# A change to a kernel

A Trainium2 kernel in raw Bass. Each change is traced through the code before it is run; then its result is given, and at the end why.

## The inputs

From the reference program:

~~~python
D_MODEL = 1024
BATCH = 1
SEQ = 512
DEPTH = 2
HEAD_DIM = 64
ATTN_HEADS = 8
ATTN_KV_HEADS = 2
ATTN_GROUP = ATTN_HEADS // ATTN_KV_HEADS
WINDOW = 128
ATTN_BLOCK = 128
ROPE_THETA = 10000.0
RET_HEADS = 4
RET_DK = 64
RET_DV = 64
RET_CHUNK = 128
GLA_HEADS = 4
GLA_DK = 32
GLA_DV = 64
GLA_CHUNK = 64
GLA_GATE_RANK = 16
GLA_GATE_NORMALIZER = 16.0
EPS = 1e-6
ATTN_W = ATTN_HEADS * HEAD_DIM
RET_W = RET_HEADS * RET_DV
GLA_W = GLA_HEADS * GLA_DV
D_MIX = ATTN_W + RET_W + GLA_W
IN_SIZES = (
    ATTN_HEADS * HEAD_DIM, ATTN_KV_HEADS * HEAD_DIM, ATTN_KV_HEADS * HEAD_DIM, ATTN_W,
    RET_HEADS * RET_DK, RET_HEADS * RET_DK, RET_HEADS * RET_DV, RET_W,
    GLA_HEADS * GLA_DK, GLA_HEADS * GLA_DK, GLA_HEADS * GLA_DV, GLA_W,
    GLA_GATE_RANK,
)
D_IN = sum(IN_SIZES)
IN_SPLITS = [int(s) for s in np.cumsum(IN_SIZES)[:-1]]
Q_BLOCK = 128
LN_EPS = 1e-5
RMS_EPS = 1e-5
N_BUCKETS = 32
MAX_DISTANCE = 2048
N_BIAS_COLS = 16
A_HEADS = 4
A_QK = 64
A_V = 128
D_V = 64
def setup_inputs(seed=0):
    out = dict(first_inputs(seed))
    for name, value in second_inputs(seed + 1).items():
        if name != "x":
            out[name + "_2"] = value
    return out
def setup_inputs(seed=0):
    import zlib
    import numpy as np
    out = dict(_drawn_inputs(seed))
    spreads = {}
    factors = {'pre_norm_gain': 3.238,
     'post_norm_gain': 5.763,
     'attn_sinks': 8.0,
     'gla_gate_b': 8.0,
     'gla_norm_gain': 7.901,
     'ev_lambda_2': 3.077,
     'ev_subln_2': 8.0,
     'od_cmp_pe_2': 7.821,
     'od_q_norm_2': 8.0,
     'od_kv_norm_2': 8.0,
     'ffn_conv_b_2': 8.0}
    for name, (base, spread) in spreads.items():
        noise = np.random.default_rng([zlib.crc32(name.encode()), seed]).standard_normal(out[name].shape)
        drawn = base * np.exp(spread * noise) if base else spread * noise
        out[name] = jnp.asarray(drawn.astype(out[name].dtype))
    for name, factor in factors.items():
        out[name] = (out[name] * factor).astype(out[name].dtype)
    return out
~~~

## The kernel

This version passes the check below. Parts that the changes do not touch are left out, as marked.

~~~python
from contextlib import ExitStack
import numpy as np
import concourse.bass as bass
from concourse import mybir
F32 = mybir.dt.float32
F32R = mybir.dt.float32r
I32 = mybir.dt.int32
ACT = mybir.ActivationFunctionType
ALU = mybir.AluOpType
AX = mybir.AxisListType
P = 128
T = 512
# ... lines 13 to 80 left out
class Side:
    def __init__(self):
        self.given, self.taken, self.last = {}, {}, None
        self.job = self.seg = self.turn = self.group = self.sq = self.step = 0
# ... lines 85 to 88 left out
        self.last = (sem, self.given[id(sem)])
        return sem
    def after(self, sem, n=1):
# ... lines 92 to 100 left out
def build(nc, io, cst, out, stop=None):
    ctx = ExitStack()
    with ctx:
# ... lines 104 to 114 left out
        S = sb("S", [2, WIDEST])
# ... lines 116 to 126 left out
        for halves, at in ((WHI, 0), (WLO, 2 * TILE)):
# ... lines 128 to 147 left out
        PS = ctx.enter_context(nc.psum_tensor("PS", [P, 8, T], F32))
# ... lines 149 to 189 left out
        GATES = SMALL[:, 860:956]
# ... lines 191 to 245 left out
        at_scores, at_scaled, at_exp, at_probs, at_turned, at_turn_free, at_values, at_mixed = (
# ... lines 247 to 288 left out
        def turned_halves(jobs, cos, sin):
            return [dict(j, how="halves", then=lambda of: dict(kind="N", chunks=[], of=of, cos=cos, sin=sin, by="dve", how="turn"))
# ... lines 291 to 321 left out
        def first_jobs(l):
# ... lines 323 to 330 left out
            jobs += [quarters(w, 3072, 16, z(GAT), [x[:, k, :].bitcast(F32) for x in (HI, LO) for k in range(KD)],
                              how="gates", l=l)]
# ... lines 333 to 351 left out
        CQT, SK, WK, SV, WV, CQ, CKV, KR, QN, QR, KN, MV, CK, CV = 0, 4, 6, 8, 9, 10, 13, 15, 16, 20, 22, 26, 30, 32
        def odd_jobs():
# ... lines 354 to 360 left out
            gates = quarters(w, 1280, 32, z(QN), raw, how="copy")
            gates_turned = dict(kind="V", chunks=[], of=gates, by="act", how="sigmoid", to=GATES)
# ... lines 363 to 371 left out
            got = [ck, cv, cqt[0], cqt[1], windows, cqt[2], cq[0], cmp[0], cq[1], cmp[1], cq[2], cmp[2], ckv[0], cmp[3],
                   ckv[1], cmp[4], sk, cmp[5], sums[0], sums[1], wk, keys, cqt[3], stacked, normed, sv, turned, gates, wv,
# ... lines 374 to 411 left out
        def unit(groups, turns, values, dst, scale, joint=False, diff=False, gates=None, late=False):
            c, side, at = 0, any(g["side"] for g in groups), 0
            for g in groups:
                g["c"], c = c, c + g["n"]
            n_main = sum(not g["side"] for g in groups)
# ... lines 417 to 419 left out
            else:
                for g in groups:
                    for a in range(2):
                        softmaxes.append((a, g["c"], g["n"], a if g["side"] else 2 * side + n_main * a + at))
                    at += not g["side"]
            return dict(groups=groups, turns=turns, values=values, dst=dst, scale=scale, joint=joint, diff=diff, gates=gates,
                        late=late, width=c, side=side, n_main=n_main, softmaxes=softmaxes)
        def group(q, k, n, bias, side=False):
            return dict(q=q, k=k, n=n, bias=bias, side=side)
# ... lines 429 to 448 left out
        def even_units():
            got = []
            for h0 in (0, 2):
                for b in UNIT_BLOCKS:
                    n = (b + 1) * B
                    bias = back(BFULL4[:, h0:h0 + 2, :], b * B + 127, n)
                    groups = [group([[half(QA + 2 * m + h0 // 2, h, b * B, B)] for h in range(2)],
                                    [[half(KA + 2 * m + h0 // 2, h, 0, n)] for h in range(2)], n, bias) for m in range(2)]
                    turns = fours([(a, kb * B, B) for kb in range(b + 1) for a in range(2)])
                    values = [(a, ztok(VA + h0 + a, kb, 0, P)) for kb in range(b + 1) for a in range(2)]
                    got.append(unit(groups, turns, values, H[:, h0:h0 + 2, b * B:b * B + B], 64 ** -0.5, diff=True))
            for t in range(2):
                for b in UNIT_BLOCKS:
                    groups, turns, values, c = [], [], [], 0
                    for br, view in ((0, BWIN), (1, BD4), (2, BD16)):
                        k0 = max(0, b - 1) if br == 0 else 0
                        n = (b + 1 - k0) * B
                        groups.append(group([[half(BQ + 2 * br + t, h, b * B, B)] for h in range(2)],
                                            [[half(BK + 2 * br + t, h, k0 * B, n)] for h in range(2)],
                                            n, back(view[:, 2 * t:2 * t + 2, :], (b - k0) * B + 127, n), side=br == 0))
                        for kb in range(k0, b + 1):
                            for a in range(2):
                                turns.append((a, c + (kb - k0) * B, B))
                                values.append((a, ztok(BV + 2 * br + t, kb, 64 * a, 64)))
                        c += n
                    got.append(unit(groups, fours(turns), values, H[:, 4 + t, b * B:b * B + B], 64 ** -0.5, joint=True))
            return got
        def odd_units():
            got = []
            for t in range(4):
                g = t // 2
                for b in UNIT_BLOCKS:
                    n = (b + 1) * B
                    q = [[half(CQT + t, h, b * B, B)] for h in range(2)]
                    rows = [slice(64 * a, 64 * a + 64) for a in range(2)]
                    groups = [group(Z[:, CQT + t, b * B:b * B + B], KCB[:, 62 * g:62 * g + 62], 31,
                                    back(BFULL8[:, 2 * t:2 * t + 2, :], B * b + 480, 31, 16), side=True)]
                    bias = back(BFULL8[:, 2 * t:2 * t + 2, :], B * b + 511, n)
                    groups += [group(q, [[Z[r, kt + (g + a) % 2, 0:n]] for a, r in enumerate(rows)], n, bias) for kt in (SK, WK)]
                    values = [(a, VC[:, g, :]) for a in range(2)]
                    turns = []
                    for br, vt in ((0, SV), (1, WV)):
                        for kb in range(b + 1):
                            for a in range(2):
                                turns.append((a, 31 + br * n + kb * B, B))
                                values.append((a, ztok(vt, kb, 64 * g, 64)))
                    gates = [GATES[:, b * 24 + br * 8 + 2 * t:b * 24 + br * 8 + 2 * t + 2] for br in range(3)]
                    got.append(unit(groups, [[(a, 0, 31) for a in range(2)]] + fours(turns), values,
                                    H[:, t, b * B:b * B + B], 64 ** -0.5, gates=gates, late=b == 0))
            for t in range(4):
                for b in UNIT_BLOCKS:
                    n = (b + 1) * B
                    r0 = [32 * ((2 * t + a) % 4) for a in range(2)]
                    q = [[half(QN + t, a, b * B, B), Z[r0[a]:r0[a] + 32, QR + t // 2, b * B:b * B + B]] for a in range(2)]
                    k = [[half(KN + t, a, 0, n), Z[r0[a]:r0[a] + 32, KR, 0:n]] for a in range(2)]
                    bias = back(CAUSAL, b * B + 127, n).unsqueeze(1).broadcast_to([P, 2, n])
                    turns = fours([(a, kb * B, B) for kb in range(b + 1) for a in range(2)])
                    values = [(a, ztok(MV + t, kb, 64 * a, 64)) for kb in range(b + 1) for a in range(2)]
                    got.append(unit([group(q, k, n, bias)], turns, values, H[:, 4 + t, b * B:b * B + B], 96 ** -0.5))
            return got
        LOWS_AT = {True: {17: (0, 1, 2, 3, 4)},
                   False: {22: (0,), 23: (1,), 24: (2,), 25: (3,), 28: (4,), 32: (5,), 33: (6,)}}
        HIGHS_AT = {True: {18: (0, 1), 19: (2, 3, 4)},
                    False: {21: (0,), 22: (1,), 23: (2,), 24: (3,), 26: (4,), 30: (5,), 34: (6,)}}
        UNITS = {"even_mix": even_units(), "odd_mix": odd_units()}
        OWNER, TURN_BANK = [], []
        def turns_collected(at):
            return max((n + 1 for n in range(at) if TURN_BANK[n] == TURN_BANK[at]), default=0)
        def count_units():
            n_unit = n_score = n_scaled = n_exp = n_prob = n_value = 0
            mains, sides = [], []
            for u in UNITS["even_mix"] + UNITS["odd_mix"]:
                u["n"], n_unit = n_unit, n_unit + 1
                for g in u["groups"]:
                    seen = sides if g["side"] else mains
                    g["free"] = (seen[-1] if seen else 0) if g["side"] else (seen[-2] if len(seen) > 1 else 0)
                    g["bank"] = 4 if g["side"] else 2 * (len(mains) % 2)
                    n_score, n_scaled = n_score + 2, n_scaled + 2
                    g["ready"], g["count"] = n_score, n_scaled
                    seen.append(n_scaled)
                n_exp += len(u["softmaxes"])
                n_prob += len(u["softmaxes"]) if not u["diff"] else 4
                n_value += 2
                u["exps"], u["probs"], u["done"] = n_exp, n_prob, n_value
                u["maxima"] = [n_scaled - 1 + a for a in range(2)] if u["joint"] else \
                    [g["count"] - 1 + a for g in u["groups"] for a in range(2)]
# ... lines 535 to 542 stand in the diff
            places = {4 * pair + i for i in range(4)}
            return max(n for n, u in enumerate(units) if any((u["place"] + i) % 10 in places for i in range(len(u["turns"]))))
        stages = [("mod", 0)]
        for l in range(LAYERS):
            stages += [(s, l) for s in ("prenorm", "proj", "mix", "out")][0 if l else 1:]
        stages += [("even_in", 0), ("even_mix", 0), ("even_out", 0), ("up", 0), ("down", 0),
                   ("odd_in", 0), ("odd_up", 0), ("odd_mix", 0), ("odd_out", 0), ("up", 1), ("down", 1)]
        if stop:
            stages = stages[:stages.index(stop) + 1]
        else:
            stages += [("store", 0)]
        def jobs_of(s, l):
            plans = {"mix": lambda: mod_steps(l), "proj": lambda: first_jobs(l),
                     "out": lambda: out_jobs(io["w_out"][l], 8, "copy"), "even_in": even_jobs,
                     "even_out": lambda: out_jobs(io["ev_w_out_2"][0], 6, "res"),
                     "odd_in": odd_jobs, "odd_up": mla_jobs,
                     "odd_out": lambda: out_jobs(io["od_w_out_2"][0], 8, "res"),
                     "up": lambda: up_jobs(l), "down": lambda: down_jobs(l)}
            return plans[s]() if s in plans else []
        N_HI = sum(len(inputs_of(s)) for s, _ in stages if s != "store")
        LINEAR = ("proj", "out", "even_in", "even_out", "up", "down", "odd_in", "odd_up", "odd_out")
        BANKS = {"mod": len(VECTORS) + KD + len(HOT_CUTS), "mix": 4}
        IDLE = {"mod": 5, "prenorm": 6, "out": 7, "even_out": 7, "down": 7, "odd_out": 7, "odd_in": 3}
        HEADS_OF = {("up", 0): 0, ("odd_in", 0): 1, ("up", 1): 2, ("store", 0): 3}
        TAILS = ("out", "even_out", "down", "odd_out")
        HOLDS = ("proj", "even_in", "odd_up")
        N_CENTRED, LAG = 4, 3
        THREE = [("even_in", 0), ("up", 0), ("odd_in", 0), ("up", 1)]
        BEFORE_THREE = [stages[n - 1] for n in range(1, len(stages)) if stages[n] in THREE]
        def squares_before(s, l):
            n = {"mod": KD, "mix": 4, "even_mix": 4, "odd_in": 5}
            return sum(KD if t in TAILS or (t, m) == ("prenorm", 1) else n.get(t, 0)
                       for t, m in stages[:stages.index((s, l))])
        def used_before(s, l):
            return sum(KD - 2 for t, _ in stages[:stages.index((s, l))] if t in TAILS + ("mod",))
        def reused(base, k):
            return base + max(1, k - 2)
        GROUPS = [[(4, 1, 0), (2, 0, 16)], [(2, 1, 16)]]
        GROUP_STEPS = [[(2, 2, 2, 3, 4, 3), (3, 2, 3)], [(2, 2, 2, 2, 0, 0), (0, 0, 0)]]
        def group_count(l, g):
            return sum(len(x) for x in GROUPS[:l]) + g + 1
        def steps_through(l, g):
            return KD + 3 + sum(len(mod_steps(x)) for x in range(l)) + sum(sum(x) for x in GROUP_STEPS[l][:g + 1])
        def split_chunks():
            c, landed, n_jobs, n_used, got = 0, [0] * SLOTS, 0, 0, []
            turn, freed = 0, [None, None, None]
            for s, l in stages:
                n_jobs += BANKS.get(s, 0)
                first = len(got)
                for j in jobs_of(s, l):
                    for i, parts in enumerate(j["chunks"]):
                        landed[c % SLOTS] += 16 * len(parts)
                        if j["kind"] == "F":
                            last = i == len(j["chunks"]) - 1
                            n_used += not last
                            done = (acc_ready, n_jobs + 1) if last else (w_used, n_used)
                            third = (s, l) in THREE and len(got) == first + 1
                            pair, turn = (2, turn) if third else (turn, 1 - turn)
                            got.append((RING[:, c % SLOTS, 0:parts[0][2], :], (loaded[c % SLOTS], landed[c % SLOTS]), c,
                                        pair, freed[pair]))
                            freed[pair] = done
                        c += 1
                    n_jobs += j["kind"] not in ("M", "N")
            return got
        N_CONST = [0]
        BIAS_IN = {"even_mix": 16 * 4, "odd_in": 16 * 6, "odd_up": 16 * 6, "odd_mix": 16 * 7}
        C_IN = 16 * 3
        ROWS_IN = 16 * sum(len(g) for g in VECTORS[1:])
        block = ctx.enter_context(nc.Block())
        @block.gpsimd
        def _(pool):
            n_const = [0]
            def load(dst, src):
                n_const[0] += 1
                pool.dma_start(dst, src).then_inc(const_in, 16)
            pool.dma_start(HOT, cst["onehot"]).then_inc(hot_in, 16)
            pool.dma_start(TABLE[0:32, :], io["rel_bias_2"]).then_inc(hot_in, 16)
            pool.wait_ge(pe_met, 1)
            pool.wait_ge(dve_met, 1)
            with nc.allow_non_contiguous_dma(reason="small operands, a feature to a partition"):
# ... lines 623 to 679 left out
        def _(pe):
# ... lines 681 to 749 left out
                    bank = begin(j["by"])
                    m = j.get("m", P)
                    if "back" in j:
                        pe.wait_ge(*freed[me.job - 1 - j["back"]])
                    if j["kind"] == "R":
                        ins = mm(bank, j["rot"], j["of"]["dst"], start=True, stop=True)
                    elif j["kind"] == "Q":
                        for i in range(j["n"]):
                            pe.wait_ge(sq_ready, n_sq + j["first"] + i + 1)
                            ins = mm(bank, j["ones"], NORM_SQ[:, j["first"] + i, :], start=(i == 0), stop=(i == j["n"] - 1))
                    elif j["kind"] == "A":
                        ins = mm(bank, STACK, j["of"]["dst"], start=True, stop=True)
                    elif j["kind"] == "V" and j["of"]["kind"] == "G":
                        for b in range(NB):
                            ins = mm(bank[:, b * 24:b * 24 + 24], j["of"]["dst"][:, b * B:b * B + B], STACK[:, 0:24],
                                     start=True, stop=True)
                    elif j["kind"] == "V":
                        tile, m = j["of"]["dst"], j["of"].get("m", P)
                        for b in range(NB):
                            ins = nc.tensor.transpose(bank[:, b * m:b * m + m], tile[:, b * B:b * B + B], IDN[0:m, 0:m])
                    elif j["kind"] == "F":
                        k, total = 0, sum(parts[0][2] for parts in j["chunks"])
                        for parts in j["chunks"]:
                            nk, i2 = parts[0][2], pairs[at_split[0]]
                            landed[at_chunk[0] % SLOTS] += 16 * len(parts)
                            at_chunk[0] += 1
                            at_split[0] += 1
                            pe.wait_ge(w_split, at_split[0])
                            for i in range(nk):
                                if meet and j is jobs[0] and k == NF - 4:
                                    pe.wait_ge(act_met, meet)
                                    pe.wait_ge(dve_met, meet)
                                if n_taken < n_inputs and (k >= n_taken or j["src"] is not src):
                                    n = 1 if j["src"] is src else n_inputs - n_taken
                                    pe.wait_ge(lo_ready, me.after(lo_ready, n))
                                    n_taken += n
                                ins = products(bank, i2, i, k, k == total - 1, j["src"])
                                k += 1
                            if k < total:
                                ins.then_inc(me.signals(w_used), 1)
                    elif j["kind"] == "G":
                        w, nk = slot(j["chunks"][0])
                        if s == "odd_in":
                            pe.wait_ge(x_shifted, 2 * KD)
                        n = len(j["reads"])
                        for k0 in range(0, n, 4):
                            for q in range(4):
                                ins = mm(bank[32 * q:32 * q + m, :], w[:, (k0 + q) % nk, 0:m], j["reads"][k0 + q],
                                         start=(k0 == 0), stop=(k0 == n - 4))
                    elif j["kind"] == "C":
                        if j["kv"] == 0 and j["h"] == 0:
                            pe.wait_ge(cmp_ready, me.after(cmp_ready))
                        for a, parts in enumerate(j["chunks"]):
                            w, nk = slot(parts)
                            for i in range(nk):
                                k = 8 * a + i
                                ins = mm(bank[:, 0:62], w[:, i, :], CMPIN[:, j["kv"], k, :], start=(k == 0), stop=(k == 15))
                    elif j["kv"] == 0:
                        w, nk = slot(j["chunks"][0])
                        for i in range(2):
                            ins = mm(bank[:, 0:62], w[:, i, :], H1[:, i, :], start=(i == 0), stop=(i == 1))
                    else:
                        w, nk = slot(j["chunks"][0])
                        for g in range(2):
                            for i in range(2):
                                ins = mm(bank[0:31, g * 64:g * 64 + 64], H1[:, i, 31 * g:31 * g + 31], w[:, i, 0:64],
                                         start=(i == 0), stop=(i == 1))
                    done(ins)
            def head_sums(ones, n, squares, of):
                for i in range(n):
                    bank = begin("act")
                    pe.wait_ge(sq_ready, squares + i + 1)
                    done(mm(bank, ones, of[:, i, :], start=True, stop=True))
            def attention(units):
                def scores(u, g):
                    if g["free"]:
                        pe.wait_ge(at_scaled, g["free"])
                    if u["gates"] and g["side"]:
                        mm(PS[:, g["bank"], 0:2 * g["n"]], g["q"], g["k"], start=True, stop=True).then_inc(at_scores, 2)
                        return
# ... lines 830 to 836 stand in the diff
                    if i == 0:
                        pe.wait_ge(at_probs, u["probs"])
                    at = u["turn"] + i
                    if turns_collected(at):
                        pe.wait_ge(at_turn_free, turns_collected(at))
                    buf = SE[u["n"] % 4]
                    for x, (a, c, w) in enumerate(u["turns"][i]):
                        c += a * u["width"]
                        ins = nc.tensor.transpose(PS[0:w, TURN_BANK[at], x * B:x * B + B], buf[:, c:c + w], IDN)
                    ins.then_inc(at_turned, 1)
                def values(u):
                    pe.wait_ge(at_turn_free, u["turned"])
                    if u["n"]:
                        pe.wait_ge(at_mixed, u["n"])
                    blocks = [(ET_SLOTS[(u["place"] + i) % 10][0:w, x, :]) for i, four in enumerate(u["turns"])
                              for x, (a, c, w) in enumerate(four)]
                    last = len(blocks) - 2
                    for a in range(2) if u["diff"] else [None]:
                        for i, ((b, v), probs) in enumerate(zip(u["values"], blocks)):
                            if a is not None and b != a:
                                continue
                            out = PS[:, 7, b * B:b * B + B] if u["diff"] else PS[64 * b:64 * b + 64, 7, 0:B]
                            ins = mm(out, v, probs, start=(i < 2), stop=(i >= last))
                            if i >= last:
                                ins.then_inc(at_values, 1)
                def head_sums():
                    pe.wait_ge(at_scaled, units[-1]["groups"][-1]["count"])
                    for k in range(4):
                        pe.wait_ge(sq_ready, n_sq + k + 1)
                        ins = mm(PS[32 * k:32 * k + 32, 0, :], ONES_128[:, 0:32], SQ4[:, k, :], start=True, stop=True)
                    ins.then_inc(sub_sums, 1)
                def head_rstd():
                    pe.wait_ge(sub_rstd, 1)
                    for k in range(4):
                        r = slice(32 * k, 32 * k + 32)
                        ins = mm(PS[:, k, :], ONES_128[r, :], RSUB[r, :], start=True, stop=True)
                    ins.then_inc(sub_spread, 1)
                even = units is UNITS["even_mix"]
                n = len(units)
                for i in range(-1, n + 4):
                    turns = range(len(units[i - 3]["turns"])) if 0 <= i - 3 < n else []
                    groups = units[i + 1]["groups"] if i + 1 < n else []
                    for x in range(max(len(turns), len(groups))):
                        if x < len(turns):
                            turn(units[i - 3], x)
                        if x < len(groups):
                            scores(units[i + 1], groups[x])
                    if 0 <= i - 4 < n:
                        values(units[i - 4])
                    if even and i == 16:
                        head_sums()
                    if even and i == 17:
                        head_rstd()
            def swa_lane(l):
                todo, n0 = swa_pairs(), 16 * l
                def scores(i):
                    u = todo[i]
                    for a in range(2):
                        if n0 + i:
                            pe.wait_ge(swa_scaled, 2 * (n0 + i) - 1 + a)
                        mm(PS[:, a, 0:u["n"]], u["q"][a], u["k"][a], start=True, stop=True).then_inc(swa_scores, 1)
                def turn(i):
                    nb = todo[i]["n"] // B
                    pe.wait_ge(swa_probs, 2 * (n0 + i + 1))
                    if n0 + i:
                        pe.wait_ge(swa_turn_free, n0 + i)
                    for a in range(2):
                        for c in range(nb):
                            ins = nc.tensor.transpose(PS[:, 4, (a * nb + c) * B:(a * nb + c + 1) * B],
                                                      pair_e(i % 3, a, 2 * B)[:, c * B:c * B + B], IDN)
                    ins.then_inc(swa_turned, 1)
                def values(i):
                    u = todo[i]
                    nb = u["n"] // B
                    pe.wait_ge(swa_turn_free, n0 + i + 1)
                    if n0 + i:
                        pe.wait_ge(swa_mixed, n0 + i)
                    for c in range(nb):
                        for a in range(2):
                            ins = mm(PS[64 * a:64 * a + 64, 5, 0:B], u["values"][c], PAIR_ET[:, i % 3, a, c, :],
# ... lines 917 to 921 left out
                for i in range(MIX_SLOTS):
                    if i + 1 < len(todo):
                        scores(i + 1)
                    if 0 <= i - 1 < len(todo):
                        turn(i - 1)
# ... lines 927 to 1108 left out
            for n_met, (s, l) in enumerate(stages, 1):
# ... lines 1110 to 1171 left out
                elif s in ("even_mix", "odd_mix"):
                    attention(UNITS[s])
# ... lines 1174 to 1200 left out
        def _(act):
# ... lines 1202 to 1253 left out
            def linear(jobs, l, tail=None, late=None, hold=False, early=False, three=False, to_three=False, loads=None):
                n, upto = 0, at_split[0] + sum(len(j["chunks"]) for j in jobs if j["kind"] == "F") if hold else len(chunks)
                weights(at_split[0] + 1)
                for i, j in enumerate(jobs):
# ... lines 1258 to 1305 left out
                    elif how == "gates":
# ... lines 1307 to 1360 left out
            def attention(units):
# ... lines 1362 to 1368 left out
                def collect(u, i):
                    four, at, ring = u["turns"][i], u["turn"] + i, u["ring"] + i
# ... lines 1371 to 1374 left out
                    fn(ET_SLOTS[(u["place"] + i) % 10][0:w, 0:len(four), :],
                        PS[0:w, TURN_BANK[at], 0:len(four) * B].rearrange("p (x q) -> p x q", x=len(four)), ACT.Copy) \
# ... lines 1377 to 1393 left out
                n, even = len(units), units is UNITS["even_mix"]
                for i in range(n + 5):
# ... lines 1396 to 1400 left out
                    turns = range(len(units[i - 3]["turns"])) if 0 <= i - 3 < n else []
                    for x in range(max(len(exps), len(turns))):
                        if x < len(exps):
                            exp(units[i - 1], x)
                        if x < len(turns):
# ... lines 1406 to 1562 left out
            for n_met, (s, l) in enumerate(stages, 1):
# ... lines 1564 to 1624 left out
                elif s in ("even_mix", "odd_mix"):
                    if s == "odd_mix":
                        act.preload_act_table(ACT.Exp)
                    attention(UNITS[s])
# ... lines 1629 to 1664 left out
        def _(dve):
# ... lines 1666 to 1732 left out
                for k in range(KD + 1):
                    if k < KD:
                        if k >= N_CENTRED:
                            centred(k)
                        dve.wait_ge(*me.last)
                        stt(X[:, k, :], X[:, k, :], LNG[:, n, k:k + 1], RS, ALU.mult, ALU.mult) \
                            .then_inc(me.signals(normed), 1)
                    if k == 2 and n < 3:
                        weights(at_split[0] + 3)
                    if k and n < 3:
                        low(k - 1, X[:, k - 1, :], LNB[:, n, k - 1:k])
            n_lo, at_split, chunks = [0], [0], split_chunks()
            def weights(upto):
                while n_lo[0] < min(upto, len(chunks)):
                    raw, i2 = chunks[n_lo[0]][0], chunks[n_lo[0]][3]
                    nk = raw.shape[1]
                    n_lo[0] += 1
                    dve.wait_ge(w_hi, n_lo[0])
                    tt(WLO[i2][:, 0:nk, :], raw, WHI[i2][:, 0:nk, :], ALU.subtract).then_inc(me.signals(w_split), 1)
            def linear(jobs, l, tail=None, hold=False, three=False, to_three=False):
                n, upto = 0, at_split[0] + sum(len(j["chunks"]) for j in jobs if j["kind"] == "F") if hold else len(chunks)
                weights(at_split[0] + 1)
                for i, j in enumerate(jobs):
                    for _ in j["chunks"] if j["kind"] == "F" else []:
                        at_split[0] += 1
                        m = at_split[0]
                        if m < len(chunks) and chunks[m][2] - chunks[m - 1][2] <= SLOTS:
                            weights(min(m + 1, upto))
                    if three and i == 1:
                        weights(at_split[0] + 2)
                    if tail is not None and j["kind"] == "F" and j["n"] >= 2:
                        squared(j["n"], tail)
                    if to_three and j["n"] == KD - 1:
                        weights(at_split[0] + 2)
                    if j["kind"] == "N":
                        {"turn": turned_by_halves, "windows": windows, "norms": norms}[j["how"]](j)
                        continue
                    if j["by"] != "dve":
                        me.emptied_by(j["by"])
                        j["evicted"] = me.emptied["act"]
                        if j["how"] == "conv":
                            dve.wait_ge(acc_free_act, me.emptied["act"])
                            g, c, a = GPAD[:, n % 2, :], CONVED[:, n % 2, :], j["j"]
                            tap = [CONVW[:, l, i, a:a + 1] for i in range(3)] + [CONVB[:, l, a:a + 1]]
                            dve.wait_ge(*me.last)
                            ts(c, g[:, 2:T + 2], tap[2], tap[3], ALU.mult, ALU.add).then_inc(me.signals(dve_step), 1)
                            dve.wait_ge(*me.last)
                            stt(c, g[:, 1:T + 1], tap[1], c, ALU.mult, ALU.add).then_inc(me.signals(dve_step), 1)
                            dve.wait_ge(*me.last)
                            stt(c, g[:, 0:T], tap[0], c, ALU.mult, ALU.add).then_inc(me.signals(conv_ready), 1)
                        continue
                    if j["kind"] == "R":
                        rope(j)
                    elif j["how"] == "gate":
                        bank = take()
                        dve.wait_ge(gelu_ready, me.after(gelu_ready))
                        dve.wait_ge(*me.last)
                        tt(HIDDEN[:, n, :], bank, GELUED[:, n % 2, :], ALU.mult).then_inc(me.signals(dve_step), 1)
                        tt(PRODUCT, bank, GELUED[:, n % 2, :], ALU.mult).then_inc(me.signals(acc_free_dve), 1)
                        dve.wait_ge(*me.last)
                        tt(HIDDEN[:, NF + n, :], PRODUCT, HIDDEN[:, n, :], ALU.subtract).then_inc(me.signals(dve_step), 1)
                        n += 1
                    elif j["how"] == "res":
                        bank = take()
                        dve.wait_ge(*me.last)
                        stt(j["dst"], j["dst"], ALPHA, bank, ALU.mult, ALU.add).then_inc(me.signals(acc_free_dve), 1)
                        if j["n"] == 1:
                            dve.wait_ge(*me.last)
                            tt(XSUM, X[:, 0, :], X[:, 1, :], ALU.add).then_inc(me.signals(dve_step), 1)
                        elif 1 < j["n"] < KD - 1:
                            dve.wait_ge(*me.last)
                            tt(XSUM, XSUM, j["dst"], ALU.add).then_inc(me.signals(dve_step), 1)
            def attention(units):
                def scaled(u):
                    if u["n"] >= 4:
                        dve.wait_ge(at_turned, every[u["n"] - 4]["turned"])
                    buf, nmax = SE[u["n"] % 4][:, 0:2 * u["width"]].rearrange("p (a t) -> p a t", a=2), UNIT_MAX[u["n"] % 2]
                    if u["n"] >= 2:
                        dve.wait_ge(at_exp, every[u["n"] - 2]["exps"])
                    for n, g in enumerate(u["groups"]):
# ... lines 1813 to 1821 stand in the diff
                                first = nmax[:, at:at + 1]
                            nc.vector.tensor_tensor_reduce(buf[:, a, g["c"]:g["c"] + g["n"]], score, g["bias"][:, a, :], -u["scale"],
                                                           first, ALU.add, ALU.min, nmax[:, at:at + 1]).then_inc(at_scaled, 1)
                def normalise(u):
                    buf, den, rden = SE[u["n"] % 4], UNIT_DEN[u["n"] % 3], UNIT_RDEN[u["n"] % 2]
                    dve.wait_ge(at_exp, u["exps"])
                    k = len(u["softmaxes"])
                    nc.vector.reciprocal(rden[:, 0:k], den[:, 0:k]).then_inc(me.signals(dve_step), 1)
                    dve.wait_ge(*me.last)
                    if u["gates"]:
                        tt(rden[:, 0:2], rden[:, 0:2], u["gates"][0], ALU.mult).then_inc(me.signals(dve_step), 1)
                        for br in (1, 2):
                            tt(rden[:, br + 1:br + 4:2], rden[:, br + 1:br + 4:2], u["gates"][br], ALU.mult) \
                                .then_inc(me.signals(dve_step), 1)
                        dve.wait_ge(*me.last)
                    if u["late"]:
                        ts(rden[:, 0:2], rden[:, 0:2], LATE, None, ALU.mult).then_inc(me.signals(dve_step), 1)
                        dve.wait_ge(*me.last)
                    if u["diff"]:
                        w = u["width"] // 2
                        for a in range(2):
                            e = buf[:, a * u["width"] + w:a * u["width"] + 2 * w]
                            ts(e, e, rden[:, 2 * a + 1:2 * a + 2], LAM, ALU.mult, ALU.mult).then_inc(me.signals(at_probs), 1)
                        dve.wait_ge(*me.last)
                        for a in range(2):
                            e0, e1 = (buf[:, a * u["width"] + m * w:a * u["width"] + m * w + w] for m in range(2))
                            stt(e0, e0, rden[:, 2 * a:2 * a + 1], e1, ALU.mult, ALU.add).then_inc(me.signals(at_probs), 1)
                        return
                    for a, c, w, at in u["softmaxes"]:
                        c += a * u["width"]
                        ts(buf[:, c:c + w], buf[:, c:c + w], rden[:, at:at + 1], None, ALU.mult).then_inc(me.signals(at_probs), 1)
                def head_scaled():
                    dve.wait_ge(sub_spread, 1)
                    dve.wait_ge(*me.last)
                    for k in range(4):
                        stt(H[:, k, :], H[:, k, :], SUBG, PS[:, k, :], ALU.mult, ALU.mult).then_inc(me.signals(normed), 1)
                n, every, even = len(units), UNITS["even_mix"] + UNITS["odd_mix"], units is UNITS["even_mix"]
                for i in range(n + 2):
                    if i < n:
                        scaled(units[i])
                    if i >= 2:
                        normalise(units[i - 2])
                    if even and i == 17:
                        head_scaled()
                    if i == n + 1 and not even:
                        weights(at_split[0] + 1)
                    for k in LOWS_AT[even].get(i, ()):
                        low(k, H[:, k, :], None, HI_MIXED)
                        if even and k == 1:
                            weights(at_split[0] + 1)
            def swa_lane(l):
                todo, n0 = swa_pairs(), 16 * l
                def scaled(i):
                    u, r = todo[i], i % 3
                    n, h0 = u["n"], 8 * l + 2 * u["t"]
                    nc.vector.tensor_copy(PAIR_S[:, r, :, n:n + 1], SINKS[:, h0:h0 + 2].unsqueeze(2)) \
                        .then_inc(me.signals(dve_step), 1)
                    for a in range(2):
                        dve.wait_ge(swa_scores, 2 * (n0 + i) + a + 1)
                        nc.vector.tensor_tensor_reduce(PAIR_S[:, r, a, 0:n], PS[:, a, 0:n], u["bias"], -64 ** -0.5,
                                                       SINKS[:, h0 + a:h0 + a + 1], ALU.add, ALU.min,
                                                       NMAX[:, 2 * r + a:2 * r + a + 1]).then_inc(swa_scaled, 1)
                def recips(i):
                    r = i % 3
                    dve.wait_ge(swa_exp, 2 * (n0 + i + 1))
                    nc.vector.reciprocal(RDEN[:, 2 * r:2 * r + 2], DEN[:, 2 * r:2 * r + 2]).then_inc(me.signals(swa_recip), 1)
                for i in range(MIX_SLOTS):
                    if i < len(todo):
                        scaled(i)
                    yield
                    if i < len(todo):
                        recips(i)
                    yield
            def state_lane(l):
                def gate_logits():
                    bank = take()
                    nc.vector.tensor_copy(z(LA), bank).then_inc(me.signals(acc_free_dve), 1)
                    dve.wait_ge(*me.last)
                    stt(z(TMP), z(LA), -1.0, z(LA), ALU.mult, ALU.max).then_inc(me.signals(gla_to_act), 1)
                    dve.wait_ge(*me.last)
# ... lines 1902 to 2076 left out
            def angles(which):
# ... lines 2078 to 2081 left out
                for n in which:
                    r, c, turns = z(23 + 3 * n), z(24 + 3 * n), z(25 + 3 * n)
# ... lines 2084 to 2086 left out
                    ts(turns, r, float(1 / (2 * np.pi)), whole, ALU.mult, ALU.add).then_inc(me.signals(dve_step), 1)
                    dve.wait_ge(*me.last)
                    ts(turns, turns, whole, None, ALU.subtract).then_inc(me.signals(dve_step), 1)
                    for part in parts:
                        dve.wait_ge(*me.last)
                        stt(r, turns, -part, r, ALU.mult, ALU.add).then_inc(me.signals(dve_step), 1)
# ... lines 2093 to 2099 left out
            for n_met, (s, l) in enumerate(stages, 1):
# ... lines 2101 to 2164 left out
                elif s in ("even_mix", "odd_mix"):
                    dve.wait_ge(bias_in, BIAS_IN[s])
                    attention(UNITS[s])
# ... lines 2168 to 2270 left out
~~~

## The check

Each version is built for the chip and then run in the instruction-level simulator with its race detector on. The run must end, and the outputs must be finite and agree with the reference within bounds. A version can fail by a data race, a semaphore race, a deadlock, NaN or inf, wrong values, a read of memory that it has not written, or a refusal by the build. The simulator fills memory that was never written with NaN and refuses most reads of bytes that still belong to an earlier tile.

## Change 1, to the kernel above

~~~diff
--- before.py
+++ after.py
@@ -535,8 +535,7 @@
                 u["turn"], u["ring"] = len(TURN_BANK), len(OWNER)
                 u["place"] = u["ring"] + (4 if u["n"] < len(UNITS["even_mix"]) else 0)
                 OWNER.extend([u] * len(u["turns"]))
-                TURN_BANK.extend([6] * len(u["turns"]) if u["n"] < len(UNITS["even_mix"]) else
-                                 [5 + (u["turn"] + i) % 2 for i in range(len(u["turns"]))])
+                TURN_BANK.extend(5 + (u["turn"] + i) % 2 for i in range(len(u["turns"])))
                 u["turned"] = len(TURN_BANK)
         count_units()
         def place_left(units, pair):
@@ -830,7 +829,8 @@
                     last = len(g["q"][0]) - 1
                     for k in range(last + 1):
                         for a in range(2):
-                            ins = mm(PS[:, g["bank"] + a, 0:g["n"]], g["q"][a][k], g["k"][a][k], start=(k == 0), stop=(k == last))
+                            out = PS[:, g["bank"], a * g["n"]:(a + 1) * g["n"]] if g["side"] else PS[:, g["bank"] + a, 0:g["n"]]
+                            ins = mm(out, g["q"][a][k], g["k"][a][k], start=(k == 0), stop=(k == last))
                             if k == last:
                                 ins.then_inc(at_scores, 1)
                 def turn(u, i):
@@ -1813,9 +1813,7 @@
                         dve.wait_ge(at_scores, g["ready"])
                         for a in range(2):
                             at = u["softmaxes"][a if u["joint"] else 2 * n + a][3]
-                            score = PS[:, g["bank"] + a, 0:g["n"]]
-                            if u["gates"] and g["side"]:
-                                score = PS[:, g["bank"], a * g["n"]:(a + 1) * g["n"]]
+                            score = PS[:, g["bank"], a * g["n"]:(a + 1) * g["n"]] if g["side"] else PS[:, g["bank"] + a, 0:g["n"]]
                             first = HUGE
                             if u["joint"] and n:
                                 dve.wait_ge(at_scaled, g["count"] - 3 + a)
~~~

### Trace

1. Hunks in order.
 - `TURN_BANK`: even units move from bank 6 alone to alternating banks 5 and 6; `turns_collected` changes with it.
 - PE `scores`: a side group writes both heads into bank `g["bank"]` = 4, at columns `a*n:(a+1)*n`, instead of banks 4 and 5.
 - DVE `scaled`: side scores are read from bank 4 at those columns in every unit, gated or not.

2. Are bank 5's old users gone? Side groups had `g["bank"] = 4`, so `bank + a` reached 5 for joint even units only. The gated odd side group returns early with one matmul into bank 4. Main groups use `2 * (len(mains) % 2)` plus a, so banks 0 to 3, and values use bank 7. After the change only turns touch bank 5 in attention.

3. Turn reuse, by hand. Even unit 0 (b=0) has turns `[(0,0,B),(1,0,B)]`, assuming `fours` groups up to four, so one turn, at=0, bank 5, with no wait on `at_turn_free`. At=1 takes bank 6, no wait. At=2 takes bank 5 and `turns_collected(2)` = 1, so turn 0 has been copied out. In general the wait is at-1, the count through at-2, the previous tenant. The first odd turn continues the parity and waits for its own bank. The printed `collect` reads `PS[0:w, TURN_BANK[at], ...]`, the same list; its waits are left out.

4. Who holds bank 5 when even_mix starts? The first turn waits `at_probs >= u["probs"]`. DVE's `normalise` waits `at_exp`, and ACT's exps follow its even_in evictions on a FIFO queue. DVE's own evictions precede `scaled`. The first write to bank 5 therefore follows earlier readers. At the end, `values` waits `at_turn_free >= u["turned"]`, so even_out finds bank 5 collected.

5. Does the packed side fit? Joint t=0, b=0: n=128, columns 0:128 and 128:256. b=1: k0=0, n=256, columns 0:256 and 256:512. b=3: k0=2, n=256 again. The maximum is 512 fp32, exactly 2 KiB and one bank. PE and DVE use the same slices.

6. Do the written bits break? Side q and k lists have one entry per head, so `last` = 0 and both matmuls have start and stop true. The second start clears bits over bank 4 but not data, as the Trainium skill says in its PSUM page, and nothing accumulates later. The first head's scores survive.

7. Does DVE read bank 4 while PE still writes head 1? `dve.wait_ge(at_scores, g["ready"])` is taken before the loop over a, and `n_score + 2` counts both heads. The next side write waits `g["free"]` = `seen[-1]`, the count after both previous reads. Reader against writer is closed, and the semaphore counts are unchanged.

8. Are the two side matmuls safe against each other? Operands are `half(BQ + 2*br + t, h, ...)` and `half(BK + 2*br + t, h, ...)` for h = 0, 1. `half` is not printed, but the odd code pairs `half(CQT + t, h, ...)` with `rows = slice(64*a, 64*a+64)`, so half h lies on partitions 64h to 64h+63. Head 0 uses array rows 0-63 and head 1 rows 64-127: two row tiles of one mode. Both outputs cover all 128 partitions of bank 4.

9. The Trainium skill's PSUM page says different row tiles may not access one bank at the same time, that software must synchronise them, and that a same-mode pair in one bank and quadrant raises PSUM_COLLISION, disjoint columns being no protection. The tensor engine page has matmuls of different row groups running concurrently, starting about 4 ns apart. Between a=0 and a=1 only `ins.then_inc(at_scores, 1)` stands; PE waits on nothing. At b=1 each streams 256 columns, so they overlap. Before the change they went to banks 4 and 5.

10. Does other printed code share a bank this way? `swa_lane` uses `PS[:, a, ...]`, main groups `bank + a`, `head_rstd` bank k per row strip k. The late units' QR matmul (32 rows) follows a 64-row one into the same bank, sometimes from another row position; that is a mixed-mode pair, so it does not settle the same-mode case. Gated side groups use one 128-row matmul.

11. Weighing. Bank rotation, capacity, bits and reader waits close. The remaining fault is the unordered pair of row-tiled writes into bank 4, first met at the first joint unit (unit 8). The forecast is a PSUM bank conflict; the doubt is whether the detector treats two matmuls on one queue as ordered, in which case the version would pass.

Verdict before the run: it fails with a data race (chance of passing: 42 in 100).

### Result

The version failed with a data race.

~~~text
PsumBankConflict: PSUM bank conflict (core 0): PE WRITE(PS) and the earlier PE WRITE(PS) both use PSUM bank 4, partitions 0-31, and nothing orders them: the earlier instruction is PE instruction #3255 and engine PE is only synchronized with PE instructions through #3242. PSUM collision: two Tensor Engine matmuls from different row tiles (stationary operands at SBUF partitions 0 and 64, tiling mode 64x128) write the same PSUM bank quadrant (partitions 0-127 and 0-127) without ordering. The PE array runs different row tiles of one tiling mode concurrently; on trn2 this is NRT error 1004 (PSUM_COLLISION) at 4 or more fp32 columns per matmul and silently wrong sums at 1-2 columns.
Prior Instruction I-4803 :  PE Matmult out=[dt.float32@PS_set+2048:[[4096, 128], [1, 256]]] in=[dt.float32@Z_51_set+9216:[[17408, 64], [1, 256]], dt.float32@Z_51_set+6272:[[17408, 64], [1, 128]]] start_tensor_calc=True stop_tensor_calc=True tile_size=(64, 128) tile_position=(0, 0)  update:S[at_scores]++1
Current Instruction I-4804 :  PE Matmult out=[dt.float32@PS_set+2304:[[4096, 128], [1, 256]]] in=[dt.float32@Z_51_set+1123328:[[17408, 64], [1, 256]], dt.float32@Z_51_set+1120384:[[17408, 64], [1, 128]]] start_tensor_calc=True stop_tensor_calc=True tile_size=(64, 128) tile_position=(64, 0)  update:S[at_scores]++1
~~~

## Trying a fix

Steps 8 and 9 found it: I-4803 and I-4804 are the joint side group's heads, stationary operands at partitions 0 and 64, 256 columns each, both in bank 4. Head 1 needs a PE wait for head 0's `at_scores` increment; returning it to bank 5 would collide with turns.

~~~diff
--- before.py
+++ after.py
@@ -830,4 +830,6 @@
                     for k in range(last + 1):
                         for a in range(2):
+                            if g["side"] and a:
+                                pe.wait_ge(at_scores, g["ready"] - 1)
                             out = PS[:, g["bank"], a * g["n"]:(a + 1) * g["n"]] if g["side"] else PS[:, g["bank"] + a, 0:g["n"]]
                             ins = mm(out, g["q"][a][k], g["k"][a][k], start=(k == 0), stop=(k == last))
~~~

`g["ready"]` counts both heads, so `g["ready"] - 1` is reached exactly when head 0 completes. All `at_scores` increments come from PE in program order, and head 1's increment follows the wait, so neither a deadlock nor a semaphore race should arise. No count changes. The remaining risk is a second fault in bank 5's new even turns, hidden because the run stopped at unit 8; the left-out collecting waits already serve the odd rotation. Chance of passing: 88 in 100.

The patched version passed the check.

The run confirms the wait and shows no second fault; it was not run on a chip. The patch cures the fault and gives up the overlap of the two heads. "hidden because the run stopped at unit 8" is too wide: PE issues the bank 5 turns of units 0 to 3 before unit 8's scores. The remark on the collecting waits guessed at left-out lines. No other printed place needs mending.

## Why change 1 failed

The deciding rule comes from the Trainium skill's PSUM page and the message, not from the code: two row tiles of one tiling mode need an order between their writes to one bank and quadrant, and disjoint columns do not supply it. Before the change `g["bank"] + a` gave the heads separate banks. A chip would be harmed too: both sources give error 1004 at four or more columns per matmul.

The trace in hindsight. Steps 8 and 9 decided it, and they hold. The layout of `half` was inferred in step 8, and the message confirms it. Step 3's b = 0 start and step 11's "unit 8" rest on `UNIT_BLOCKS`, which is left out; the message's pair has n = 256 and its stationary operand starts at column 128 of a 512-column tile (6272 = 12 × 512 + 128), so it is a b = 1 pair. A b = 0 joint unit run earlier would have had the same unordered pair, so `UNIT_BLOCKS` probably does not begin with 0 and step 3's b = 0 start is probably false; its rule for reusing a bank does not depend on it. Step 3 also left the waits of `collect` open; the patched version keeps the bank 5 and 6 rotation and passed. The first result settles the doubt in step 11: the checker does not take one queue's order as enough for different row tiles.

To carry over. When a change lets two matmuls write one PSUM bank and quadrant, compare the start partitions of their operands: between different row tiles of one tiling mode, the first matmul's completion must be ordered before the second, by a wait, a chain of waits or an explicit drain, even on one queue and at disjoint columns.
